# A change to a kernel

A Trainium2 kernel in raw Bass. Each change is traced through the code before it is run; then its result is given, and at the end why.

## The inputs

From the reference program:

~~~python
D_MODEL = 2048
BATCH = 1
SEQ = 512
DEPTH = 1
DEC_BATCH = 8
DEC_SEQ = 4
PAST_LEN = 1024
PAGE_SIZE = 128
N_HEADS = 8
HEAD_DIM = 128
ATTN_WIDTH = N_HEADS * HEAD_DIM
ROT_DIM = HEAD_DIM // 4
ROPE_THETA = 500000.0
IDX_HEADS = 16
IDX_DIM = 64
IDX_ROT_DIM = IDX_DIM // 4
TOPK_MAX = 256
Q_BLOCK = 128
POOL_WINDOWS = (2, 4, 8, 16)
N_POOL_GROUPS = len(POOL_WINDOWS)
POOL_WIDTH = D_MODEL - ATTN_WIDTH
POOL_GROUP_DIM = POOL_WIDTH // N_POOL_GROUPS
POOL_STATE = max(POOL_WINDOWS) - 1
MIX_WIDTH = ATTN_WIDTH + POOL_WIDTH
IN_SPLITS = (ATTN_WIDTH, ATTN_WIDTH, ATTN_WIDTH, ATTN_WIDTH,
             IDX_HEADS * IDX_DIM, IDX_DIM, IDX_HEADS, POOL_WIDTH, POOL_WIDTH)
IN_COLS = sum(IN_SPLITS)
DEEPNORM_ALPHA = (2 * DEPTH) ** 0.25
DEEPNORM_BETA = (8 * DEPTH) ** -0.25
LN_EPS = 1e-5
kernel_name = 'hybrid_dsa_pool_decode_step'
_drawn_inputs = setup_inputs
def setup_inputs(seed: int = 0) -> dict:
    key = jax.random.key(seed)
    ks = jax.random.split(key, 13)
    n_pages = PAST_LEN // PAGE_SIZE
    n_pool = (DEC_BATCH * n_pages * 5) // 4
    f32 = jnp.float32
    x_prompt = jax.random.normal(ks[0], (BATCH, SEQ, D_MODEL), f32)
    x_sample = jax.random.normal(ks[1], (DEC_BATCH, DEC_SEQ, D_MODEL), f32)
    cache_k = jax.random.normal(ks[2], (DEPTH, n_pool, PAGE_SIZE, N_HEADS, HEAD_DIM), f32)
    cache_v = jax.random.normal(ks[3], (DEPTH, n_pool, PAGE_SIZE, N_HEADS, HEAD_DIM), f32)
    cache_kidx = jax.random.normal(ks[4], (DEPTH, n_pool, PAGE_SIZE, IDX_DIM), f32)
    state_pool = jax.random.normal(ks[5], (DEPTH, DEC_BATCH, POOL_STATE, POOL_WIDTH), f32)
    page_table = jax.random.permutation(ks[6], n_pool)[:DEC_BATCH * n_pages].reshape(DEC_BATCH, n_pages).astype(jnp.int32)
    col_scale = np.ones((IN_COLS,), np.float32)
    col_scale[2 * ATTN_WIDTH:3 * ATTN_WIDTH] = DEEPNORM_BETA
    w_in = jax.random.normal(ks[7], (DEPTH, D_MODEL, IN_COLS), f32) * (D_MODEL ** -0.5) * jnp.asarray(col_scale)
    w_pool = jax.random.normal(ks[8], (DEPTH, N_POOL_GROUPS, POOL_GROUP_DIM, POOL_GROUP_DIM), f32) * (POOL_GROUP_DIM ** -0.5)
    pool_scale = 1.0 + 0.1 * jax.random.normal(ks[9], (DEPTH, POOL_WIDTH), f32)
    w_out = jax.random.normal(ks[10], (DEPTH, MIX_WIDTH, D_MODEL), f32) * (MIX_WIDTH ** -0.5) * DEEPNORM_BETA
    ln_g = 1.0 + 0.02 * jax.random.normal(ks[11], (DEPTH, D_MODEL), f32)
    ln_b = 0.02 * jax.random.normal(ks[12], (DEPTH, D_MODEL), f32)
    return {'x_prompt': x_prompt, 'x_sample': x_sample, 'cache_k': cache_k, 'cache_v': cache_v,
            'cache_kidx': cache_kidx, 'state_pool': state_pool, 'page_table': page_table,
            'w_in': w_in, 'w_pool': w_pool, 'pool_scale': pool_scale, 'w_out': w_out,
            'ln_g': ln_g, 'ln_b': ln_b}
def setup_inputs(seed=0):
    import zlib
    import numpy as np
    out = dict(_drawn_inputs(seed))
    spreads = {}
    factors = {'cache_k': 3.447,
     'cache_v': 2.674,
     'cache_kidx': 3.067,
     'pool_scale': 3.187,
     'ln_g': 2.904,
     'ln_b': 2.906}
    for name, (base, spread) in spreads.items():
        noise = np.random.default_rng([zlib.crc32(name.encode()), seed]).standard_normal(out[name].shape)
        drawn = base * np.exp(spread * noise) if base else spread * noise
        out[name] = __import__('jax').numpy.asarray(drawn.astype(out[name].dtype))
    for name, factor in factors.items():
        out[name] = (out[name] * factor).astype(out[name].dtype)
    return out
~~~

## The kernel

This version passes the check below. Parts that the changes do not touch are left out, as marked.

~~~python
from contextlib import ExitStack
import concourse.bass as bass
from concourse import mybir
ALU = mybir.AluOpType
ACT = mybir.ActivationFunctionType
AX = mybir.AxisListType
F32 = mybir.dt.float32
F32R = mybir.dt.float32r
BF16 = mybir.dt.bfloat16
I32 = mybir.dt.int32
P = 128
D = 2048
# ... lines 13 to 15 left out
NT = 4
NS = NB * NT
T = NP_ + NS
HT = T // 2
TT = NP_ // P
H = 8
IH = 16
ID = 64
PAGES = 8
PAST = PAGES * P
L = PAST + NS
TOPK_P = 128
TOPK_S = 256
ROUND = 8
GROUPS = 4
WINDOWS = (2, 4, 8, 16)
# ... lines 32 to 37 stand in the diff
EPS = 1e-5
MASKED = -1e30
PICKED = -3e38
Q0, K0, V0, GA0, QI0, KI0, U0, GB0 = 0, 1024, 2048, 3072, 4096, 5120, 5200, 6224
KW = 80
HU = KC // 2
TRI = [0, 128, 384, 768, 1280]
# ... lines 45 to 50 left out
class Turn:
    def __init__(self, slot, before):
        self.slot, self.full, self.free, self.read = slot, before + 1, before + 1, before + 2
# ... lines 54 to 56 left out
class Banks:
    def __init__(self, banks):
        self.used = dict.fromkeys(banks, 0)
    def stage(self, names, banks, times=1):
        assert times == 1 or len(names) % len(banks) == 0, len(names)
        step = len(names) // len(banks)
        table = {name: (banks[k % len(banks)], self.used[banks[k % len(banks)]] + k // len(banks))
                 for k, name in enumerate(names)}
        assert len(table) == len(names)
        for k in range(len(names)):
            self.used[banks[k % len(banks)]] += times if times == 1 else 0
        for b in banks if times > 1 else ():
            self.used[b] += times * step
        def at(name, i=None, ago=0):
            b, n = table[name]
            return Turn(b, n if i is None else i * step + (n - ago * step))
        return at
class Steps:
    def __init__(self, eng, sem):
        self.eng, self.sem, self.done, self.i, self.per = eng, sem, 0, None, 0
    def value(self):
        return self.done if self.i is None else self.i * self.per + self.done
    def step(self, ins):
        ins.then_inc(self.sem, 1)
        self.done += 1
# ... lines 82 to 88 left out
def layer_program(nc, x_prompt, x_sample, cache_k, cache_v, cache_kidx, state_pool, page_table,
                  w_in, w_pool, pool_scale, w_out, ln_g, ln_b, square, idx_rot, head_rot, windows,
                  y_prompt, y_sample, p_k, p_v, p_kidx, p_pool, s_k, s_v, s_kidx, s_pool):
    ds = bass.ds
    ctx = ExitStack()
    with ctx:
        def sem(name):
            return ctx.enter_context(nc.semaphore(name))
        def sems(name, n):
            return [sem(f"{name}{j}") for j in range(n)]
        def sb(name, shape, dt=F32, where=ctx):
            return where.enter_context(nc.sbuf_tensor(name, shape, dt))
# ... lines 101 to 108 left out
        qS = sb("qS", [P, H, NS])
        kS = sb("kS", [P, H, NS])
        vS = sb("vS", [NS, H, P])
        gateS = sb("gateS", [P, H, NS])
        sq = sb("sq", [P, 288])
        ident, causal, newmask = sq[:, 0:P], sq[:, P:2 * P], sq[0:NS, 256:288]
        pageT = sb("pageT", [1, NB * PAGES], I32)
        halfscale = sb("halfscale", [P, H])
        stat = sb("stat", [P, 32])
        outer = ExitStack()
        scoreS = sb("scoreS", [NS, L], F32, outer)
# ... lines 120 to 127 left out
        with ExitStack() as s:
# ... lines 129 to 133 left out
            kiPage = sb("kiPage", [P, NB * PAGES, ID], F32, s)
            kiPT = sb("kiPT", [P, 2, 4, P], F32, s)
            scoreST = sb("scoreST", [P, PAGES, NS], F32, s)
            scoreSTn = sb("scoreSTn", [NS, NS], F32, s)
            qiS = sb("qiS", [P, 2, IH, NS], F32, s)
            qiN = sb("qiN", [P, H, NS], F32, s)
            kiN = sb("kiN", [P, 5, ID], F32, s)
        with ExitStack() as s:
            qT = sb("qT", [P, 2, T], F32, s)
            kT = sb("kT", [P, 2, T], F32, s)
            vN = sb("vN", [P, 2, TT, P], F32, s)
            kN = sb("kN", [P, 5, P], F32, s)
            gate = sb("gate", [P, 2, T], F32, s)
            tanhC = sb("tanhC", [P, T], F32, s)
            prob = sb("prob", [P, TRI[4]], F32, s)
# ... lines 149 to 158 stand in the diff
            win = sb("win", [P, 2, UW], F32, s)
            pooledS = sb("pooledS", [P, 2, NS], F32, s)
            wp = sb("wp", [P, 2, 256], F32, s)
            hist = sb("hist", [NB * HIST, 2, P], F32, s)
            uN = hist[0:NS]
# ... lines 164 to 170 stand in the diff
            mv = sb("mv", [P, 5, 2], F32, s)
            std = sb("std", [P, 5], F32, s)
        flat = mixed[:].rearrange("p k t -> p (k t)")
        gbc, bbc = flat[:, 0:D], flat[:, D:2 * D]
        acc = [ctx.enter_context(nc.psum_tensor(f"acc{j}", [P, 2, 512], F32)) for j in range(2)]
        four = (4, 5, 6, 7)
        bank = {j: ctx.enter_context(nc.psum_tensor(f"bank{j}", [P, 512], F32)) for j in four}
        dropD = nc.dram_tensor("dropD", [NS, L], F32, kind="Internal").ap()
# ... lines 179 to 186 left out
        bank_free = {j: sem(f"bank_free{j}") for j in four}
# ... lines 188 to 204 left out
        drop_ready = sem("drop_ready")
# ... lines 206 to 209 left out
        dve_steps = sem("dve_steps")
# ... lines 211 to 213 left out
        drop_out = sem("drop_out")
        mask_in = sems("mask_in", 2)
        pad_ready = sem("pad_ready")
        k_in = sems("k_in", 2)
        v_in = sems("v_in", 4)
        v_free = sems("v_free", 4)
# ... lines 220 to 225 stand in the diff
        pooled_ready = sem("pooled_ready")
        un_sent = sem("un_sent")
        mix_high = sem("mix_high")
        mix_low = sem("mix_low")
# ... lines 230 to 240 left out
        banks = Banks(four)
        xb = banks.stage([f"x{t}{q}" for t in range(TT + 1) for q in range(4)], four)
        ab = banks.stage(["wi"], four)
        def rt(place):
            return [f"{place}{e}{t}" for e in range(2) for t in (1, 2, 3)]
        rb = banks.stage([*rt("r0"), *rt("r1")], four, 4)
        zb = banks.stage(["T0", "T1", "ki", "kis", *rt("z"), *(u for n in range(NB) for u in (f"R{n}", f"T{n + 2}")
                                                               if u not in ("T8", "T9"))], four)
        nb = banks.stage(["Rn", "S0", "S1", "Sn"], four)
        def c_uses(X):
            return [f"{u}{X}" for u in ("P0", "P1", "O0", "P2", "O1", "P3", "O2", "O3")]
        cb = banks.stage(["v0", "vs0", "v1", "vs1", "k0", "ks0", "S00", "S10", "S20", "S30", "k1", "ks1",
# ... lines 253 to 262 stand in the diff
            return bank[b.slot]
        def stand_alone(eng):
            eng.sem_inc(apart, 1)
        block = ctx.enter_context(nc.Block())
# ... lines 267 to 269 left out
        def _(sp):
            def load_unit(view, half, col, t, width=P):
                sp.wait_ge(stage_ready[t.slot], t.free)
                stand_alone(sp)
                sp.dma_start(rawW[:, t.slot, :, 0:width],
                             view[:, half * HU:(half + 1) * HU, ds(col, width)]).then_inc(w_landed[t.slot], 16)
# ... lines 276 to 283 left out
            sp.dma_start(s_pool[0, :, 0:HIST - NT, :], state_pool[0, :, NT:HIST, :]).then_inc(spool_sent, 16)
# ... lines 285 to 288 left out
            def load_page(cache, dst, page, done):
                sp.dma_start(dst, cache[ds(page, 1)].rearrange("a p n -> p (a n)")).then_inc(done, 16)
# ... lines 291 to 294 left out
            with sp.Fori(0, 4) as i:
                for j in range(2):
                    load_tile(w_view, QI0 + (2 * i + j) * P, TILE_A + j, i, 2)
                    for q in range(4):
                        b = xb(f"x{TT}{q}")
                        sp.wait_ge(bank_free[b.slot], b.read)
# ... lines 301 to 327 left out
            sp.wait_ge(bank_free[b.slot], b.read)
# ... lines 329 to 333 left out
            def group(g, last):
                def pool_loads():
                    b = bb("m1s", g, ago=1)
                    sp.wait_ge(bank_full[b.slot], b.full)
                    stand_alone(sp)
                    sp.wait_ge(un_sent, 64 * g + 32)
                    for j in range(2):
                        sp.dma_start(hist[:, j, :], state_pool[0].rearrange("b r c -> (b r) c")[:, ds((2 * g + j) * P, P)]
                                     ).then_inc(hist_in[j], 16)
                    sp.dma_start(wp[:], w_pool[0, ds(g, 1)].rearrange("g (c p) d -> p (g c) d", p=P)).then_inc(wp_in, 16)
                def mask(X):
# ... lines 345 to 353 stand in the diff
                    sp.wait_ge(v_free[t.slot], t.free)
                    load_page(cv, vPage[:, t.slot, :, :].rearrange("p h d -> p (h d)"), page, v_in[t.slot])
                def unit(j):
                    tile, half = 2 + j // 2, j % 2
# ... lines 358 to 392 left out
            for name in ("m1p", "m1s"):
                b = bb(name, GROUPS - 1)
                sp.wait_ge(bank_free[b.slot], b.read)
            sp.wait_ge(un_sent, 32 * (2 * GROUPS + 1))
# ... lines 397 to 415 left out
            sp.wait_ge(kn_sent, 32 * (H + 1))
            sp.wait_ge(vn_sent[0], 32 * (H // 2 + 1))
            sp.wait_ge(vn_sent[1], 32 * (H // 2 + 1))
            sp.wait_ge(un_sent, 32 * (2 * GROUPS + 1))
        @block.gpsimd
        def _(pool):
# ... lines 422 to 433 left out
            pool.tensor_tensor(y[:, 1, :], y[:, 1, :], gbc, ALU.mult).then_inc(pool_steps, 1)
            pool.wait_ge(pool_steps, 1)
            pool.tensor_tensor(y[:, 1, :], y[:, 1, :], bbc, ALU.add).then_inc(y_ready[1], 1)
            pool.wait_ge(y_scaled, 1)
            pool.tensor_tensor(y[:, 3, :], y[:, 3, :], bbc, ALU.add).then_inc(y_ready[3], 1)
        @block.scalar
        def _(act):
            def high(tile, half, i=None, per=0, width=P):
# ... lines 442 to 447 left out
                act.activation(wH[:, t.slot, :, 0:width], rawW[:, t.slot, :, 0:width],
                               ACT.Copy).then_inc(high_ready[t.slot], 1)
# ... lines 450 to 455 left out
            def out_of(b, dst, src):
                act.activation(dst, src, ACT.Copy).then_inc(bank_free[b.slot], 1)
# ... lines 458 to 463 left out
            for t in range(TT + 1):
# ... lines 465 to 468 left out
                for q in range(4):
                    b = xb(f"x{t}{q}")
                    src = bank_wait(act, b)[:, 0:4 * n]
                    act.activation(actH[:, 4 * q:4 * q + 4, t * P:t * P + n],
                                   src.rearrange("p (k t) -> p k t", k=4), ACT.Copy).then_inc(x_high, 1)
            for q in range(4):
                b = xb(f"x{TT}{q}")
                act.wait_ge(bank_free[b.slot], b.read)
# ... lines 477 to 481 left out
            act.activation(halves(kiT[0:ID, :]), src[0:ID], ACT.Copy).then_inc(copied, 1)
# ... lines 483 to 533 left out
            with act.Fori(0, 4) as i:
                def values(X):
# ... lines 536 to 540 left out
                    out_of(b2, vS[:, ds(2 * i + X, 1), :].rearrange("p a d -> p (a d)"), bank_wait(act, b2)[0:NS, 0:P])
                    act.wait_ge(bank_free[b.slot], b.read)
                    act.dma_start(p_v[0, 0, :, ds(2 * i + X, 1), :].rearrange("(t p) a d -> p t (a d)", p=P),
                                  vN[:, X, :, :]).then_inc(vn_sent[X], 16)
                    act.wait_ge(bank_free[b2.slot], b2.read)
                    act.dma_start(s_v[0, :, :, ds(2 * i + X, 1), :].rearrange("b t a d -> (b t) (a d)"),
                                  vS[:, ds(2 * i + X, 1), :].rearrange("p a d -> p (a d)")).then_inc(vn_sent[X], 16)
                def keys(X):
                    b, b2 = cb(f"k{X}", i), cb(f"ks{X}", i)
                    src = bank_wait(act, b)
                    act.wait_ge(kn_sent, 64 * i + 32 * X + 32)
                    out_of(b, kN[:, 0:TT, :].rearrange("p t d -> p (t d)"), src[:])
                    out_of(b2, kN[0:NS, TT, :], bank_wait(act, b2)[0:NS, 0:P])
                def keys_out(X):
                    b, b2 = cb(f"k{X}", i), cb(f"ks{X}", i)
                    act.wait_ge(bank_free[b.slot], b.read)
                    act.dma_start(p_k[0, 0, :, ds(2 * i + X, 1), :].rearrange("(t p) a d -> p t (a d)", p=P),
                                  kN[:, 0:TT, :]).then_inc(kn_sent, 16)
                    act.wait_ge(bank_free[b2.slot], b2.read)
# ... lines 560 to 563 left out
                def exps(X):
                    for t in range(TT):
                        b = cb(f"S{t}{X}", i)
                        act.wait_ge(bank_free[b.slot], b.read)
                        pr = prob[:, TRI[t]:TRI[t + 1]]
                        act.activation(pr, pr, ACT.Exp, bias=stat[:, t:t + 1], scale=-1.0,
                                       accum_out=stat[:, 8 + t:9 + t]).then_inc(exp_ready, 1)
                def probs_turned(X, tiles):
                    for t in tiles:
                        b = cb(f"P{t}{X}", i)
                        src = bank_wait(act, b)
                        if t >= 2:
                            bank_wait(act, cb(f"O{t - 2}{X}", i))
                        out_of(b, probT[:, t % 2, 0:t + 1, :].rearrange("p s t -> p (s t)"), src[:, 0:(t + 1) * P])
                for j in range(8):
# ... lines 579 to 606 left out
                    act.activation(halves(dst), src, ACT.Copy).then_inc(copied, 1)
# ... lines 608 to 615 left out
            for t in range(TT):
                b = cb(f"O{t}1", 3)
                act.wait_ge(bank_free[b.slot], b.read)
            act.wait_ge(kn_sent, 32 * (H + 1))
            for X in range(2):
                act.wait_ge(vn_sent[X], 32 * (H // 2 + 1))
            act.activation(stat[:, 30:31], halfscale[:, 0:1], ACT.Copy).then_inc(c_done, 1)
            act.wait_ge(drop_ready, 1)
            act.dma_start(dropD, scoreS[:]).then_inc(drop_out, 16)
            with act.Fori(0, GROUPS) as g:
                def keys_copied(X, lo, hi):
                    for n in range(lo, hi, 2):
                        b = bb(f"K{n}{'ab'[X]}", g)
                        out_of(b, kPT[:, 1, :, :].rearrange("p h k -> p (h k)"), bank_wait(act, b)[:])
                def sample_view(ap, lo, hi):
                    return ap[:, HIST + NP_:UW].rearrange("p (b r) -> p b r", b=NB)[:, :, lo:hi]
                def history(t):
                    b = bb(f"h{t}", g)
                    src = bank_wait(act, b)[:, 0:NB * HIST].rearrange("p (b r) -> p b r", b=NB)
                    act.wait_ge(pooled_ready, 2 * g + t + 1)
                    out_of(b, sample_view(U[:, t], 0, HIST), src)
                def copy_tile(t):
                    src, copied = projected(TILE_B + t, g, 4)
                    if t < 2:
                        if t == 0:
                            bank_wait(act, bb("m1s", g, ago=1))
# ... lines 642 to 644 left out
                        act.activation(sample_view(U[:, t], HIST, UE),
                                       src[:, 1, NP_ - HT:HT].rearrange("p (b r) -> p b r", b=NB),
                                       ACT.Copy).then_inc(copied, 1)
                    else:
                        if t == 3:
                            act.wait_ge(gate_ready, H + 2 * g + 1)
                        act.activation(halves(rot[:]), src, ACT.Tanh, scale=0.5)
                        act.activation(halves(raw[:, t - 2]), src, ACT.Copy).then_inc(copied, 1)
                def last_rows(t):
                    b = bb(f"u{t}", g)
                    src = bank_wait(act, b)
                    act.wait_ge(un_sent, 64 * g + 32 * t + 32)
                    act.activation(uN[0:HIST, 0, :], src[0:HIST, 0:P], ACT.Copy)
                    out_of(b, uN[:, 1, :], src[0:NS, P:2 * P])
                    act.wait_ge(bank_free[b.slot], b.read)
                    col = ds((2 * g + t) * P, P)
                    act.dma_start(p_pool[0, 0, :, col], uN[0:HIST, 0, :]).then_inc(un_sent, 16)
                    act.dma_start(s_pool[0, :, HIST - NT:HIST, col], uN[:, 1, :]).then_inc(un_sent, 16)
                for X in range(2):
# ... lines 664 to 666 left out
                    else:
                        last_rows(1)
                    high(TILE_B + 2 * X + 2, 0, g, 4)
                    keys_copied(X, 9, 13)
                    if X == 0:
# ... lines 672 to 692 stand in the diff
                b = bb(name, GROUPS - 1)
                act.wait_ge(bank_free[b.slot], b.read)
            b = bb("OTb", GROUPS - 1)
            act.wait_ge(bank_free[b.slot], b.read)
            for k in range(KC):
                act.activation(actH[:, k, :], mixed[:, k, :], ACT.Copy).then_inc(mix_high, 1)
            with act.Fori(0, 7) as i:
                for j in range(2):
                    high(TILE_D + j + 2, 0, i, 2)
                    src, copied = projected(TILE_D + j, i, 2)
                    act.activation(halves(raw[:, j]), src, ACT.Copy).then_inc(copied, 1)
                    high(TILE_D + j + 2, 1, i, 2)
            for j in range(2):
                src, copied = projected(TILE_D + 14 + j)
                act.activation(halves(raw[:, j]), src, ACT.Copy).then_inc(copied, 1)
# ... lines 708 to 710 left out
            for t in range(TT + 1):
                n = P if t < TT else NS
                act.activation(y[0:n, t, :], y[0:n, t, :], ACT.Identity, bias=stat[0:n, 8 + t:9 + t],
                               scale=stat[0:n, t:t + 1]).then_inc(norm_ready, 1)
        @block.tensor
        def _(pe):
# ... lines 717 to 723 left out
            def unit(tile, half, i=None, per=0, width=P, quarters=(0, 1), chunk_ready=None):
                t, u = turn(tile, 2, i, per), turn(2 * tile + half, 4, i, 2 * per)
                if 0 in quarters:
                    pe.wait_ge(stage_ready[u.slot], u.read)
# ... lines 728 to 742 left out
            def take(b):
                pe.wait_ge(bank_free[b.slot], b.free)
                return bank[b.slot]
            def full(b, last):
                last.then_inc(bank_full[b.slot], 1)
            def copied(tile, i=None, per=0):
                t = turn(tile, 2, i, per)
                pe.wait_ge(acc_copied[t.slot], t.read)
# ... lines 751 to 765 left out
            for q in range(4):
                b = xb(f"x{TT}{q}")
                pe.wait_ge(bank_free[b.slot], b.read)
# ... lines 769 to 791 left out
            def pages_turned(n):
                b = zb(f"T{n}")
                dst = take(b)
                for a in range(PAGES // 2):
                    at = n * PAGES + 2 * a
                    last = pe.transpose(dst[:, a * P:(a + 1) * P], kiPage[:, at:at + 2, :].rearrange("p a d -> p (a d)"), ident)
                full(b, last)
            pe.wait_ge(kip_in, 16 * NB * PAGES)
# ... lines 800 to 808 left out
            pe.wait_ge(qi_ready, H + 1)
# ... lines 810 to 812 left out
            for n in range(NB):
                b, b2 = zb(f"T{n}"), zb(f"R{n}")
                dst = take(b2)
                pe.wait_ge(bank_free[b.slot], b.read)
# ... lines 817 to 826 left out
            pe.wait_ge(bank_free[b.slot], b.read)
# ... lines 828 to 835 left out
            with pe.Fori(0, 4) as i:
# ... lines 837 to 856 left out
                def values_of(X, t):
                    bv, bp, b = cb(f"v{X}", i), cb(f"P{t}{X}", i), cb(f"O{t}{X}", i)
                    dst = take(b)
                    pe.wait_ge(bank_free[bv.slot], bv.read)
                    pe.wait_ge(bank_free[bp.slot], bp.read)
# ... lines 862 to 900 left out
            with pe.Fori(0, GROUPS) as g:
                def quarter(X, n):
                    unit(TILE_B + 2 * X + n // 4, n // 2 % 2, g, 4, quarters=(n % 2,))
                def key_pages(X, beside):
                    def turned(n):
                        pair, hp = n // 4, n % 4
# ... lines 907 to 909 left out
                        b = bb(f"K{n}{'ab'[X]}", g)
                        dst = take(b)
                        for e in range(2):
                            for a in range(2):
                                last = pe.transpose(dst[:, (2 * e + a) * P:(2 * e + a + 1) * P],
                                                    kPage[:, 1 - k.slot, a, 2 * hp + e, :], ident)
                        full(b, last)
                    def products(n):
                        pair, hp = n // 4, n % 4
                        b, st = bb(f"K{n}{'ab'[X]}", g), b67(f"S{pair // 2}{'ab'[X]}", g)
                        pe.wait_ge(bank_free[b.slot], b.read)
                        if n == 0:
                            pe.wait_ge(pad_ready, 2 * g + X + 1)
                        if n % 8 == 0:
# ... lines 924 to 932 stand in the diff
                    for n in range(16):
                        if n + 1 < 16:
                            turned(n + 1)
                        beside(n)
                        products(n)
                def new_keys(X):
# ... lines 939 to 985 stand in the diff
                    dst = take(b)
                    pe.wait_ge(hist_in[t], 16 * g + 16)
                    full(b, pe.transpose(dst[:, 0:NB * HIST], hist[:, t, :], ident[0:NB * HIST, 0:NB * HIST]))
                def last_rows(t):
                    b = bb(f"u{t}", g)
                    dst = take(b)
                    copied(TILE_B + t, g, 4)
                    pe.transpose(dst[0:HIST, 0:P], U[:, t, NP_:NP_ + HIST], ident)
                    full(b, pe.transpose(dst[0:NS, P:2 * P], newU[:, t, :], ident))
# ... lines 995 to 1049 left out
        def _(dve):
            own = Steps(dve, dve_steps)
            n = 0
            for t in range(TT + 1):
                m = P if t < TT else NS
                for q in range(4):
# ... lines 1056 to 1058 left out
                    at = (slice(None), slice(4 * q, 4 * q + 4), slice(t * P, t * P + m))
                    dve.tensor_tensor(actL[at], bank[b.slot][:, 0:4 * m].rearrange("p (k t) -> p k t", k=4),
                                      actH[at].bitcast(F32), ALU.subtract).then_inc(bank_free[b.slot], 1)
# ... lines 1062 to 1070 left out
            def copied(tile, i=None, per=0):
                t = turn(tile, 2, i, per)
                dve.wait_ge(acc_copied[t.slot], t.read)
# ... lines 1074 to 1082 left out
            dve.tensor_copy(wiN[:, :, 2:2 + IH], bank_wait(dve, b)[:, 0:3 * IH].rearrange("p (t h) -> p t h", t=3)
                            ).then_inc(bank_free[b.slot], 1)
            dve.wait_ge(bank_free[b.slot], b.read)
            own.wait()
            def add_head(b, before, t, r, h):
                sc = scoreP[:, TRI[t] - P:TRI[t + 1] - P]
                dve.wait_ge(relu_full[r.slot], r.full)
                dve.wait_ge(bank_free[before.slot], before.read)
# ... lines 1091 to 1106 left out
            dve.wait_ge(qi_ready, H + 1)
# ... lines 1108 to 1113 left out
            for b in behind[-3:]:
                dve.wait_ge(bank_free[b.slot], b.read)
            for t in (1, 2, 3):
                at = TRI[t + 1] - 2 * P
# ... lines 1118 to 1147 left out
            dve.tensor_reduce(scoreSTn[:], v.rearrange("p h t -> p t h"), AX.X, ALU.add).then_inc(bank_free[b.slot], 1)
            for half in range(2):
                b = nb(f"S{half}")
                dve.tensor_copy(scoreS[:, 512 * half:512 * (half + 1)], bank_wait(dve, b)[0:NS, :]
                                ).then_inc(bank_free[b.slot], 1)
            b = nb("Sn")
            dve.tensor_tensor(scoreS[:, PAST:L], bank_wait(dve, b)[0:NS, 0:NS], newmask, ALU.add
                              ).then_inc(bank_free[b.slot], 1)
            dve.wait_ge(bank_free[b.slot], b.read)
# ... lines 1157 to 1173 left out
            with dve.Fori(0, 4) as i:
# ... lines 1175 to 1178 left out
                def softmax(X):
                    for t in range(TT):
                        b = cb(f"S{t}{X}", i)
                        src = bank_wait(dve, b)
                        stand_alone(dve)
                        dve.tensor_tensor_reduce(prob[:, TRI[t]:TRI[t + 1]], src[:, 0:(t + 1) * P],
                                                 keepP[:, TRI[t]:TRI[t + 1]], -SCALE, 3e38, ALU.add, ALU.min,
                                                 stat[:, t:t + 1]).then_inc(bank_free[b.slot], 1)
                    for t in range(TT):
# ... lines 1188 to 1191 left out
                        dve.tensor_scalar(pr, pr, stat[:, 16 + t:17 + t], None, ALU.mult).then_inc(prob_ready, 1)
                def gated(X, tiles):
                    for t in tiles:
                        b = cb(f"O{t}{X}", i)
                        cols = slice(t * P, (t + 1) * P)
                        dve.scalar_tensor_tensor(mixed[:, ds(2 * i + X, 1), cols].rearrange("p a t -> p (a t)"),
                                                 bank_wait(dve, b)[:, 0:P], 0.5, gate[:, X, cols],
                                                 ALU.mult, ALU.mult).then_inc(bank_free[b.slot], 1)
# ... lines 1200 to 1223 left out
                gated(1, range(TT))
                own.leave(4)
            own.wait()
            dve.tensor_scalar(scoreS[:], scoreS[:], PICKED / 1.5, MASKED, ALU.is_gt, ALU.mult).then_inc(drop_ready, 1)
# ... lines 1228 to 1258 stand in the diff
                    dve.wait_ge(wtab_in, 16)
                    u, src = U[:, t, :], U[:, t, :]
                    for lv in range(4):
                        lo, w = (2 << lv) - 1, 1 << lv
                        dst = win[:, lv % 2, :]
                        own.step(dve.scalar_tensor_tensor(dst[:, lo:UW], src[:, lo - w:UW - w], wtab[:, ds(g * WT + lv, 1)],
                                                          src[:, lo:UW], ALU.mult, ALU.add))
                        own.wait()
                        src = dst
                    inv = wtab[:, ds(g * WT + 4, 1)]
                    samples = lambda ap: ap[:, HIST + NP_:UW].rearrange("p (b r) -> p b r", b=NB)[:, :, HIST:UE]
                    dve.scalar_tensor_tensor(pooledS[:, t, :].rearrange("p (b r) -> p b r", b=NB),
                                             samples(src), inv, samples(u), ALU.mult, ALU.subtract)
                    b = bb(f"u{t}", g)
                    dve.wait_ge(bank_full[b.slot], b.full)
                    dve.scalar_tensor_tensor(u[:, 2 * HIST:HIST + NP_], src[:, 2 * HIST:HIST + NP_], inv,
                                             u[:, 2 * HIST:HIST + NP_], ALU.mult, ALU.subtract)
                    first = win[:, 0, HIST:2 * HIST]
                    own.step(dve.tensor_tensor(first, src[:, HIST:2 * HIST], wtab[:, ds(g * WT + 5, HIST)], ALU.mult))
# ... lines 1278 to 1280 left out
                def make_gate(t):
                    copied(TILE_B + 2 + t, g, 4)
                    dve.scalar_tensor_tensor(raw[:, t, :], rot[:], 1.0, raw[:, t, :], ALU.add, ALU.mult
                                             ).then_inc(gate_ready, 1)
                for X in range(2):
                    queries(X)
                    keys_copied(X)
                    softmax(X)
                    pool_inputs(X)
                    if X == 1:
# ... lines 1291 to 1297 stand in the diff
                dve.wait_ge(gate_ready, 2 * g + H + 2)
                for e in range(2):
                    for part, cols in (("p", slice(0, NP_)), ("s", slice(NP_, T))):
                        b = bb(f"m{e}{part}", g)
                        dve.scalar_tensor_tensor(mixed[:, ds(H + 2 * g + e, 1), cols].rearrange("p a t -> p (a t)"),
                                                 bank_wait(dve, b)[:, 0:cols.stop - cols.start],
                                                 halfscale[:, ds(2 * g + e, 1)], raw[:, e, cols],
                                                 ALU.mult, ALU.mult).then_inc(bank_free[b.slot], 1)
                own.leave(GROUPS)
# ... lines 1307 to 1311 left out
            def residual(d, j, i):
                b = yb(f"yp{j}", i)
                at = y[:, 0:TT, ds(d * P, P)]
                dve.scalar_tensor_tensor(at, at, ALPHA, bank_wait(dve, b)[:].rearrange("p (t c) -> p t c", t=TT),
                                         ALU.mult, ALU.add).then_inc(bank_free[b.slot], 1)
                b = yb(f"ys{j}", i)
                at = y[0:NS, TT, ds(d * P, P)]
                dve.scalar_tensor_tensor(at, at, ALPHA, bank_wait(dve, b)[0:NS, 0:P], ALU.mult, ALU.add
                                         ).then_inc(bank_free[b.slot], 1)
                dve.wait_ge(bank_free[b.slot], b.read)
# ... lines 1322 to 1337 left out
            dve.tensor_scalar(mv[:, :, 1], mv[:, :, 1], EPS, None, ALU.add).then_inc(var_ready, 1)
# ... lines 1339 to 1344 left out
            for t in (0, 2, 3, 4):
# ... lines 1346 to 1353 left out
                dve.tensor_tensor(y[0:m, t, :], y[0:m, t, :], bbc[0:m], ALU.add).then_inc(y_ready[t], 1)
def rotation(dim, rotated, rows):
    import numpy as np
    half = rotated // 2
# ... lines 1358 to 1405 left out
~~~

## The check

Each version is built for the chip and then run in the instruction-level simulator with its race detector on. The run must end, and the outputs must be finite and agree with the reference within bounds. A version can fail by a data race, a semaphore race, a deadlock, NaN or inf, wrong values, a read of memory that it has not written, or a refusal by the build. The simulator fills memory that was never written with NaN and refuses most reads of bytes that still belong to an earlier tile.

## Change 1, to the kernel above

~~~diff
--- before.py
+++ after.py
@@ -32,6 +32,8 @@
 HIST = 15
 UE = HIST + NT
 UW = HIST + NP_ + NB * UE
+QUARTERS, SPAN = 4, P // 4
+HALF = H // QUARTERS
 SCALE = 128.0 ** -0.5
 ISCALE = 1.0 / 32.0
 ALPHA = 2.0 ** 0.25
@@ -149,10 +151,10 @@
             probT = sb("probT", [P, 2, TT, P], F32, s)
         outer.close()
         with ExitStack() as s:
-            probS = sb("probS", [NS, L], F32, s)
+            probS = sb("probS", [P, L], F32, s)
             vPage = sb("vPage", [P, 4, H, P], F32, s)
             kPT = sb("kPT", [P, 2, 2, 2 * P], F32, s)
-            qPad = sb("qPad", [P, 2, H * (NS + NT)], F32, s)
+            qPad = sb("qPad", [P, 2, HALF * (P + NT)], F32, s)
             probST = sb("probST", [P, PAGES, NS], F32, s)
             probSTn = sb("probSTn", [NS, NS], F32, s)
             U = sb("U", [P, 2, UW], F32, s)
@@ -164,7 +166,7 @@
             newU = sb("newU", [P, 2, NS], F32, s)
             wtab = sb("wtab", [P, GROUPS * WT], F32, s)
             kPage = sb("kPage", [P, 2, 2, H, P], F32, s)
-            outS = probS[0:NT, 0:H * P].rearrange("p (h d) -> p h d", h=H)
+            outS = probS[:, 0:HALF * P].rearrange("p (a d) -> p a d", a=HALF)
         with ExitStack() as s:
             y = sb("y", [P, 5, D], F32, s)
             bn = sb("bn", [P, 5, KC, 6], F32, s)
@@ -220,6 +222,7 @@
         max_ready = sem("max_ready")
         exps_ready = sem("exps_ready")
         probS_ready = sem("probS_ready")
+        probS_clear = sem("probS_clear")
         hist_in = sems("hist_in", 2)
         wtab_in = sem("wtab_in")
         wp_in = sem("wp_in")
@@ -253,10 +256,12 @@
                           *c_uses(0), "S01", "S11", "S21", "S31", *c_uses(1)], four, 4)
         def key_uses(X, lo, hi):
             return [f"K{n}{X}" for n in range(lo, hi)]
+        def probs_uses(X):
+            return [f"Pt{n}{X}" for n in range(3)]
         bb = banks.stage([*key_uses("a", 0, 9), "h0", *key_uses("a", 9, 13), "h1", *key_uses("a", 13, 16), "Sna", "u0",
-                          "Pta", "OTa", *key_uses("b", 0, 9), "u1", *key_uses("b", 9, 16), "Snb", "Ptb", "OTb",
-                          "m0p", "m0s", "m1p", "m1s"], (4, 5), GROUPS)
-        b67 = banks.stage([f"{w}{half}{X}" for X in "ab" for w in "SO" for half in range(2)], (6, 7), GROUPS)
+                          *probs_uses("a"), "OTa", *key_uses("b", 0, 9), "u1", *key_uses("b", 9, 16), "Snb",
+                          *probs_uses("b"), "OTb", "m0p", "m0s", "m1p", "m1s"], (4, 5), GROUPS)
+        b67 = banks.stage([f"{w}{X}" for X in "ab" for w in ("S0", "S1", "O")], (6, 7), GROUPS)
         yb = banks.stage(["yp0", "ys0", "yp1", "ys1"], four, 8)
         def bank_wait(eng, b):
             eng.wait_ge(bank_full[b.slot], b.full)
@@ -345,9 +350,12 @@
                     b = bb("OTa", g) if X else bb("OTb", g, ago=1)
                     sp.wait_ge(bank_full[b.slot], b.full)
                     sp.wait_ge(drop_out, 16)
-                    stand_alone(sp)
-                    sp.dma_start(probS[:], dropD[ds((2 * g + X) * NT, NT), :].unsqueeze(0).to_broadcast([H, NT, L])
-                                 ).then_inc(mask_in[X], 16)
+                    sp.wait_ge(probS_clear, 1)
+                    for j in range(QUARTERS):
+                        stand_alone(sp)
+                        sp.dma_start(probS[SPAN * j:SPAN * j + HALF * NT, :],
+                                     dropD[ds((2 * g + X) * NT, NT), :].unsqueeze(0).to_broadcast([HALF, NT, L])
+                                     ).then_inc(mask_in[X], 16)
                 def value_page(X, p):
                     t = turn(8 * X + p, 4, g, 16)
                     page = page_number(cv, (2 * g + X) * PAGES + p)
@@ -672,21 +680,24 @@
                         history(1)
                     keys_copied(X, 13, 16)
                     act.wait_ge(max_ready, 2 * g + X + 1)
-                    act.activation(probS[:], probS[:], ACT.Exp, bias=stat[0:NS, 20:21], scale=-1.0,
-                                   accum_out=stat[0:NS, 21:22]).then_inc(exps_ready, 1)
+                    act.activation(probS[:], probS[:], ACT.Exp, bias=stat[:, 20:21], scale=-1.0,
+                                   accum_out=stat[:, 21:22]).then_inc(exps_ready, 1)
                     copy_tile(2 * X)
                     high(TILE_B + 2 * X + 2, 1, g, 4)
                     if X == 0:
                         last_rows(0)
-                    b = bb(f"Pt{'ab'[X]}", g)
-                    src = bank_wait(act, b)
-                    act.activation(probST[:].rearrange("p a t -> p (a t)"), src[:, 0:PAGES * NS], ACT.Copy)
-                    out_of(b, probSTn[:], src[0:NS, PAGES * NS:(PAGES + 1) * NS])
+                    for n in range(3):
+                        b = bb(f"Pt{n}{'ab'[X]}", g)
+                        src = bank_wait(act, b)
+                        if n < 2:
+                            out_of(b, probST[:, 4 * n:4 * n + 4, :].rearrange("p a (j r) -> p (a j) r", j=QUARTERS),
+                                   src[:].rearrange("p (a r) -> p a r", r=SPAN)[:, :, 0:HALF * NT])
+                        else:
+                            out_of(b, probSTn[:].rearrange("p (j r) -> p j r", j=QUARTERS),
+                                   src[0:NS, 0:P].rearrange("p (j r) -> p j r", j=QUARTERS)[:, :, 0:HALF * NT])
                     high(TILE_B + 2 * X + 3, 0, g, 4)
-                    for half in range(2):
-                        b = b67(f"O{half}{'ab'[X]}", g)
-                        out_of(b, outS[:, 4 * half:4 * half + 4, :].rearrange("p h d -> p (h d)"),
-                               bank_wait(act, b)[0:NT, :])
+                    b = b67(f"O{'ab'[X]}", g)
+                    out_of(b, outS.rearrange("p a d -> p (a d)"), bank_wait(act, b)[:, 0:HALF * P])
                     copy_tile(2 * X + 1)
                     high(TILE_B + 2 * X + 3, 1, g, 4)
             for name in ("m1p", "m1s"):
@@ -924,9 +935,10 @@
                             take(st)
                         for e in range(2):
                             h = 2 * hp + e
-                            last = pe.matmul(bank[st.slot][0:NS, pair % 2 * 256:pair % 2 * 256 + 256],
+                            at = h % QUARTERS * SPAN
+                            last = pe.matmul(bank[st.slot][at:at + SPAN, pair % 2 * 256:pair % 2 * 256 + 256],
                                              qPad[:, X, h * NS:(h + 1) * NS], kPT[:, n % 2, e, :],
-                                             start=(h == 0), stop=(h == H - 1))
+                                             start=(h < QUARTERS), stop=(h >= QUARTERS))
                         if n % 8 == 7:
                             full(st, last)
                     turned(0)
@@ -939,47 +951,56 @@
                     b = bb(f"Sn{'ab'[X]}", g)
                     dst = take(b)
                     for h in range(H):
-                        last = pe.matmul(dst[0:NS, 0:NS], qPad[:, X, h * NS:(h + 1) * NS], kS[:, h, :],
-                                         start=(h == 0), stop=(h == H - 1))
+                        at = h % QUARTERS * SPAN
+                        last = pe.matmul(dst[at:at + SPAN, 0:NS], qPad[:, X, h * NS:(h + 1) * NS], kS[:, h, :],
+                                         start=(h < QUARTERS), stop=(h >= QUARTERS))
                     full(b, last)
                 def probs_turned(X):
-                    b = bb(f"Pt{'ab'[X]}", g)
-                    dst = take(b)
-                    pe.wait_ge(probS_ready, 2 * g + X + 1)
-                    stand_alone(pe)
-                    for p in range(PAGES):
-                        pe.transpose(dst[:, p * NS:(p + 1) * NS], probS[:, p * P:(p + 1) * P], ident[0:NS, 0:NS])
-                    full(b, pe.transpose(dst[0:NS, PAGES * NS:(PAGES + 1) * NS], probS[:, PAST:L], ident[0:NS, 0:NS]))
+                    for n in range(3):
+                        b = bb(f"Pt{n}{'ab'[X]}", g)
+                        dst = take(b)
+                        if n == 0:
+                            pe.wait_ge(probS_ready, 2 * g + X + 1)
+                            stand_alone(pe)
+                        if n < 2:
+                            for p in range(4):
+                                last = pe.transpose(dst[:, p * P:(p + 1) * P],
+                                                    probS[:, (4 * n + p) * P:(4 * n + p + 1) * P], ident)
+                        else:
+                            last = pe.transpose(dst[0:NS, 0:P], probS[:, PAST:L], ident)
+                        full(b, last)
                 def value_pages(X, lo, hi):
-                    outs = [b67(f"O{half}{'ab'[X]}", g) for half in range(2)]
+                    o = b67(f"O{'ab'[X]}", g)
                     def products(h, probs, values, start, stop):
-                        return pe.matmul(bank[outs[h // 4].slot][0:NT, h % 4 * P:(h % 4 + 1) * P], probs, values,
-                                         start=start and h % 4 == 0, stop=stop and h % 4 == 3, skip_group_check=True)
+                        a, j = h // QUARTERS, h % QUARTERS
+                        return pe.matmul(bank[o.slot][j * SPAN:j * SPAN + NT, a * P:(a + 1) * P], probs, values,
+                                         start=start and a == 0, stop=stop and a == HALF - 1, skip_group_check=True)
+                    def column(h):
+                        a, j = h // QUARTERS, h % QUARTERS
+                        return slice((j * HALF + a) * NT, (j * HALF + a + 1) * NT)
                     if lo == 0:
-                        for b in outs:
-                            take(b)
-                        bp = bb(f"Pt{'ab'[X]}", g)
-                        pe.wait_ge(bank_free[bp.slot], bp.read)
+                        take(o)
+                        for n in (1, 2):
+                            bp = bb(f"Pt{n}{'ab'[X]}", g)
+                            pe.wait_ge(bank_free[bp.slot], bp.read)
                     for p in range(lo, hi):
                         v = turn(8 * X + p, 4, g, 16)
                         pe.wait_ge(v_in[v.slot], 16 * v.full)
                         for h in range(H):
-                            last = products(h, probST[:, p, h * NT:(h + 1) * NT], vPage[:, v.slot, h, :], p == 0, False)
+                            last = products(h, probST[:, p, column(h)], vPage[:, v.slot, h, :], p == 0, False)
                         last.then_inc(v_free[v.slot], 1)
                     if hi == PAGES:
                         for h in range(H):
-                            last = products(h, probSTn[:, h * NT:(h + 1) * NT], vS[:, h, :], False, True)
-                            if h % 4 == 3:
-                                full(outs[h // 4], last)
+                            last = products(h, probSTn[:, column(h)], vS[:, h, :], False, True)
+                        full(o, last)
                 def output_turned(X):
                     b = bb(f"OT{'ab'[X]}", g)
                     dst = take(b)
-                    for half in range(2):
-                        o = b67(f"O{half}{'ab'[X]}", g)
-                        pe.wait_ge(bank_free[o.slot], o.read)
+                    o = b67(f"O{'ab'[X]}", g)
+                    pe.wait_ge(bank_free[o.slot], o.read)
                     stand_alone(pe)
-                    for h in range(H):
-                        last = pe.transpose(dst[:, h * NT:(h + 1) * NT], outS[:, h, :], ident[0:NT, 0:NT])
+                    for a in range(HALF):
+                        last = pe.transpose(dst[:, a * P:(a + 1) * P], outS[:, a, :], ident)
                     full(b, last)
                 def history(t):
                     b = bb(f"h{t}", g)
@@ -1228,31 +1249,35 @@
             dve.wait_ge(c_done, 1)
             own.step(dve.memset(U[:, :, 0:HIST], 0.0))
             own.step(dve.memset(qPad[:], 0.0))
+            dve.wait_ge(drop_out, 16)
+            dve.memset(probS[:], 0.0).then_inc(probS_clear, 1)
             own.wait()
             with dve.Fori(0, GROUPS) as g:
                 own.enter(g, 2 * 6)
                 def queries(X):
-                    dve.tensor_copy(qPad[:, X, :].rearrange("p (h c) -> p h c", h=H)[:, :, 0:NT],
-                                    qS[:, :, ds((2 * g + X) * NT, NT)]).then_inc(pad_ready, 1)
+                    dve.tensor_copy(qPad[:, X, :].rearrange("p (a c) -> p a c", a=HALF)[:, :, 0:P]
+                                    .rearrange("p a (j r) -> p a j r", j=QUARTERS)[:, :, :, 0:NT],
+                                    qS[:, :, ds((2 * g + X) * NT, NT)].rearrange("p (a j) t -> p a j t", a=HALF)
+                                    ).then_inc(pad_ready, 1)
                 def keys_copied(X):
                     for n in range(0, 16, 2):
                         b = bb(f"K{n}{'ab'[X]}", g)
                         dve.tensor_copy(kPT[:, 0, :, :].rearrange("p h k -> p (h k)"), bank_wait(dve, b)[:]
                                         ).then_inc(bank_free[b.slot], 1)
                 def softmax(X):
-                    dve.wait_ge(mask_in[X], 16 * g + 16)
+                    dve.wait_ge(mask_in[X], 16 * QUARTERS * (g + 1))
                     parts = ((b67(f"S0{'ab'[X]}", g), 0, 512), (b67(f"S1{'ab'[X]}", g), 512, PAST), (bb(f"Sn{'ab'[X]}", g), PAST, L))
                     for n, (b, lo, hi) in enumerate(parts):
                         src = bank_wait(dve, b)
                         stand_alone(dve)
-                        dve.tensor_tensor_reduce(probS[:, lo:hi], src[0:NS, 0:hi - lo], probS[:, lo:hi], -SCALE, 3e38,
-                                                 ALU.add, ALU.min, stat[0:NS, 16 + n:17 + n]).then_inc(bank_free[b.slot], 1)
+                        dve.tensor_tensor_reduce(probS[:, lo:hi], src[:, 0:hi - lo], probS[:, lo:hi], -SCALE, 3e38,
+                                                 ALU.add, ALU.min, stat[:, 16 + n:17 + n]).then_inc(bank_free[b.slot], 1)
                     dve.wait_ge(bank_free[b.slot], b.read)
-                    dve.tensor_reduce(stat[0:NS, 20:21], stat[0:NS, 16:19], AX.X, ALU.min).then_inc(max_ready, 1)
+                    dve.tensor_reduce(stat[:, 20:21], stat[:, 16:19], AX.X, ALU.min).then_inc(max_ready, 1)
                     dve.wait_ge(exps_ready, 2 * g + X + 1)
-                    own.step(dve.reciprocal(stat[0:NS, 22:23], stat[0:NS, 21:22]))
+                    own.step(dve.reciprocal(stat[:, 22:23], stat[:, 21:22]))
                     own.wait()
-                    dve.tensor_scalar(probS[:], probS[:], stat[0:NS, 22:23], None, ALU.mult
+                    dve.tensor_scalar(probS[:], probS[:], stat[:, 22:23], None, ALU.mult
                                       ).then_inc(probS_ready, 1)
                 def pool_inputs(t):
                     copied(TILE_B + t, g, 4)
@@ -1291,7 +1316,7 @@
                         make_gate(0)
                     b = bb(f"OT{'ab'[X]}", g)
                     dve.scalar_tensor_tensor(mixed[:, 0:H, ds(NP_ + (2 * g + X) * NT, NT)],
-                                             bank_wait(dve, b)[:, 0:NS].rearrange("p (h t) -> p h t", h=H), 0.5,
+                                             bank_wait(dve, b)[:, 0:HALF * P].rearrange("p (h r) -> p h r", r=SPAN)[:, :, 0:NT], 0.5,
                                              gateS[:, :, ds((2 * g + X) * NT, NT)], ALU.mult, ALU.mult
                                              ).then_inc(bank_free[b.slot], 1)
                 make_gate(1)
~~~

### Trace

1. Hunks in order.
- Constants QUARTERS=4, SPAN=32, HALF=2.
- probS becomes [128,1056]; qPad goes from 2x288 to 2x264 floats; outS becomes all rows of probS, columns 0:256, as [P,2,128].
- New semaphore probS_clear.
- bb now has three Pt uses per X; b67 becomes S0, S1, O per X.
- SP mask: four DMAs of 8 rows each.
- ACT: exp over 128 rows, three Pt copies, one O copy.
- PE: score products at partitions 32j, Pt over three bank uses, values into one bank, two output transposes.
- DVE: clear of probS, new queries layout, softmax over 128 rows, strided read of OT.

2. qPad. Queries put head h=4a+j at 132a+32j, four columns wide. The stationary slice is 32h..32h+32 = 128a+32j onward, so the head sits at offset 4a. h=0: columns 0..4. h=3: slice 96..128, head at 96. h=4: slice 128..160, head at 132; head 3 ended at 100. h=7: slice 224..256, head at 228..232. Does a neighbour leak in? Head h-1 ends at start-32+4a+4, at most start-24; head h+1 begins at or after start+32. The other columns are zero from `dve.memset(qPad[:], 0.0)`. Score row is 32j+4a+t, and rows 8..31 of each quadrant are exact zeros.

3. Accumulation flags for scores. For each pair, h=0..3 set start in quadrants 0..3 and h=4..7 add and stop. Does one start clear another open group? The PSUM page of the Trainium skill puts the zero region at bank x written quadrant, so the four groups are independent. Pair 1's start at columns 256:512 clears bits over pair 0, whose sums are already complete, and data stays. Sn does the same over columns 0:32. Starts at 0/32/64/96 with M=32 are legal column tiles.

4. Values. Output is rows 32j..32j+4, columns 128a. `start and a == 0` fires on h=0..3 at p=0; h=4..7 then find clear bits and overwrite columns 128:256. Later pages add. Each quadrant has its own start, so no partial sum is lost; `skip_group_check=True` remains.

5. b67 order: S0a on 6, S1a on 7, Oa on 6, S0b on 7, S1b on 6, Ob on 7; six names over two banks, step 3. ACT reads `bank_wait(act, b)[:, 0:HALF * P]`, all 128 rows, though only 4 per quadrant were just written. Are the rest unwritten? Oa follows S0a in bank 6 and Ob follows S0b in bank 7, both filled over 128 rows and 512 columns. The leftovers are finite scores or zeros.

6. Those leftovers go to outS, that is probS columns 0:256. Next trip the mask DMA replaces rows 32j..32j+8; rows 8..31 keep 0 or an old probability. With zero scores, TTR gives a finite value, the exponent is min-x, at most 0, and the sum is at least 1, so the reciprocal is finite. On the first trip these rows are 0 from the memset. They cannot reach useful outputs: the copies take only r in 0:8, and OT takes only r in 0:4.

7. Clear and mask order. DVE waits c_done and `drop_out` 16, clears probS, then increments probS_clear. Is there a circle? ACT issues the dropD DMA before its group loop after drop_ready, which DVE raises earlier. No circle. SP waits `probS_clear, 1`, then sends four DMAs. Dest [8,1056] against source [2,4,1056]: row 4a+t gets mask row t, which is what step 2 wants. DVE waits 64(g+1): 64 at g=0, 192 at g=2, 256 at g=3, the full total each time for four transfers. DVE's touch of rows 8..31 after its own memset is ordered through SP and mask_in. ACT's outS write reaches the next TTR through O free, the PE transpose, OT full, SP and mask_in.

8. bb list: 20 uses up to u0 (indices 0..19), Pt0a..Pt2a at 20, 21, 22, OTa 23, Kb 24..32, u1 33, K9b..K15b 34..40, Snb 41, Ptb 42..44, OTb 45, m 46..49. Fifty names, 25 per bank. Pt0a bank 4, Pt1a bank 5, Pt2a bank 4.

9. New blocking: `take` for Pt2 needs ACT to have copied Pt0. Does ACT reach that? ACT first does copy_tile(2X), high(2X+2,1) and, for X=0, last_rows(0). For X=0 PE's u0 waits `copied(TILE_B + t...)`, so tile 0 is already past ACT, and u0 stands before Pt in the stage. For X=1 Pt1b follows Snb in bank 5, freed by DVE. Tile 2's products have to be issued before probs_turned; the PE call order is left out. value_pages already waited for ACT's Pt copy in the earlier code, after the same ACT predecessors, so the new wait only moves that point forward to within probs_turned. Only work placed between the two calls could matter, and quarter's numbering makes tile 2X+1 the natural occupant, which ACT does not need before Pt0. No cycle appears in printed lines.

10. Pt contents. Page p transposes to columns 128(p%4)+32j+r. ACT views 512 as 16x32, takes 0:8, and writes probST as (page, j, r): column 8j+4a+t. `column(h)` starts at (2j+a)*4, equal. h=5: j=1, a=1, start 12, source row 36..40; correct. probSTn has the same form from [32,128]. The destination merge (a j) has strides 32 and 8, four j each, so it folds.

11. value_pages waits for Pt1 and Pt2; Pt0's copy is implied, since PE passed take(Pt2) in bank 4. ACT writing outS over probS waits for O full, and the O products follow the probs transposes, PE completing matmuls in order. probST reuse is behind Pt full, which follows the previous value products.

12. Output. outS[:, a, :] is [128,128], transposed with full ident to columns 128a+32j+t. DVE's (h r) view with r=32 gives h=4a+j and takes 0:4, shape [P,8,4] as gateS. Operands are one PSUM, one SBUF; legal. The queries copy has three free dims on each side, legal.

13. Space. probS is the same 4224 bytes per partition; qPad shrinks by 192 bytes, so later buffers such as U and kPage slide down by 192. The early loads' guards and some outer buffers are left out. The visible early writes to U, qPad and probS wait for c_done. Stat columns 16..22 widen to 128 rows, all written by DVE or ACT before being read.

14. Weighing. The arithmetic of rows, columns, flags and counts agrees everywhere. The riskiest new access is ACT's read of all 128 rows of the O bank, closed by the 128-row score products into the same bank; next is PE's inner wait on Pt0's copy, whose surroundings are partly unseen. The forecast is a pass.

Verdict before the run: it passes the check (chance of passing: 80 in 100).

### Result

The version passed the check. It also gave the right result on a Trainium2 chip.

## Why change 1 passed

A near version failed with a data race:

~~~text
RaceCondition: Single-core race (core 0)
WRITE(probS) without proper synchronization with prior op WRITE(scoreS) which is DVE instruction #545, but this WRITE is only synchronized with DVE instructions through #544.
Prior Instruction I-6750 : DVE TensorScalarPtr wait:S[dve_steps]>=294 out=[dt.float32@scoreS_set:[[1056, 32], [1, 1056]]] in=[dt.float32@scoreS_set:[[1056, 32], [1, 1056]], -200000000000000000000000000000000000000, -1000000000000000000000000000000] op0=AluOpType.is_gt reverse0=False op1=AluOpType.mult reverse1=False apply_transpose=False is_tensor_scalar_addr=False is_scalar_tensor_tensor=False is_tensor_tensor_scan=False negate_second_output=False  update:S[drop_ready]++1
[cut]
~~~

From that version to this one:

~~~diff
--- before.py
+++ after.py
@@ -1250,4 +1250,5 @@
             own.step(dve.memset(U[:, :, 0:HIST], 0.0))
             own.step(dve.memset(qPad[:], 0.0))
+            dve.wait_ge(drop_out, 16)
             dve.memset(probS[:], 0.0).then_inc(probS_clear, 1)
             own.wait()
~~~

The riskiest spot is the new clear of `probS`. `scoreS` is allocated under `outer`, which `outer.close()` ends just before `probS` is placed, and the message shows that the two overlap. The last DVE write to `scoreS` is the `tensor_scalar` that ends in `.then_inc(drop_ready, 1)`. It does not increment `dve_steps` itself, and no `own.wait()` stands between it and the clear. `c_done` does not cover it either, because ACT raises it before `act.wait_ge(drop_ready, 1)`.

The added `dve.wait_ge(drop_out, 16)` closes this. ACT waits on `drop_ready`, then issues `act.dma_start(dropD, scoreS[:])`, and `drop_out` reaches 16 only when that DMA has finished. The clear therefore follows both the write and the DMA's read of `scoreS`.

The near version lacks only that wait. Its message names DVE #545, the `scoreS` write with `update:S[drop_ready]++1`, against a `WRITE(probS)` ordered only through #544. The writer is the `memset`, since the SP mask loads already wait for `drop_out` and every other write to `probS` comes after those loads. A race with the DMA's read is likely as well, but the message does not name it.

The deciding rule comes from the message: two VectorE writes to shared bytes need a synchronised path. The VectorE page agrees that its DRAIN is not a data-visibility fence.

The row layout holds too: each quadrant has its own start flag, and the 128-row score products fill the O bank's spare rows.

The trace in hindsight. The forecast was right. The outcome rests on steps 2 to 6, 10 and 12, which follow heads, flags and rows correctly, and on step 7, which quotes the `drop_out` wait. Step 7 uses that wait only to rule out a circle. Neither it nor step 13 says that `probS` lies over `scoreS`, so the one risk the near version exposes was passed without being named. Step 9 leaned on the left-out PE call order and on a guess about the "natural occupant" between the calls; step 13 leaned on left-out guards for early loads. The pass settles both for the simulator, and the chip run gave the right result.

To carry over. When a change adds an early clear of a buffer placed after an `outer.close()`, find the last write and the last DMA read of the closed buffers it may overlay, and check that a wait covers both, even when the writer is the same engine.
